# A change to a kernel

A Trainium2 kernel in Tile for eight cores. Each change is traced through the code before it is run; then its result is given, and at the end why.

## The inputs

From the reference program:

~~~python
D_MODEL = 2048
BATCH = 1
SEQ = 256
DEPTH = 2
GRID_W = 64
N_BRANCH = 4
BRANCH_W = D_MODEL // N_BRANCH
SHORT_CONV = 3
HEAD_DIM = 64
N_Q_HEADS = BRANCH_W // HEAD_DIM
N_KV_HEADS = 2
KV_W = N_KV_HEADS * HEAD_DIM
Q_BLOCK = 128
ROPE_THETA = 10000.0
RWKV_N = 64
RWKV_H = BRANCH_W // RWKV_N
DECAY_LORA = 96
ICLR_LORA = 96
LONG_CONV = 31
RMS_EPS = 1e-6
GN_EPS = 64e-5
LN_EPS = 1e-5
SPLIT_SIZES = (
    BRANCH_W, BRANCH_W, BRANCH_W, BRANCH_W,
    BRANCH_W, KV_W, KV_W, BRANCH_W,
    BRANCH_W, BRANCH_W, BRANCH_W, BRANCH_W,
    BRANCH_W, BRANCH_W, BRANCH_W,
    N_BRANCH * D_MODEL,
)
P_IN = 13 * BRANCH_W + 2 * KV_W + N_BRANCH * D_MODEL
kernel_name = "bidir_parallel_hybrid_conv_gqa_rwkv7_conformer"
_first_inputs = setup_float32
_narrow_inputs = setup_float32
~~~

The reference program's inputs, by name, type and shape, before any split over the cores:

~~~text
x: bfloat16 [1, 256, 2048]
norm_g: bfloat16 [2, 2048]
w_in: bfloat16 [2, 2048, 15104]
b_gate: bfloat16 [2, 4, 2048]
conv_a_w: bfloat16 [2, 3, 512]
q_norm_g: bfloat16 [2, 64]
k_norm_g: bfloat16 [2, 64]
w0: bfloat16 [2, 2, 512]
w_lora_a: bfloat16 [2, 2, 2048, 96]
w_lora_b: bfloat16 [2, 2, 96, 512]
a0: bfloat16 [2, 2, 512]
a_lora_a: bfloat16 [2, 2, 2048, 96]
a_lora_b: bfloat16 [2, 2, 96, 512]
mu_rkv: bfloat16 [2, 2, 3, 512]
k_k: bfloat16 [2, 512]
k_a: bfloat16 [2, 512]
r_k: bfloat16 [2, 8, 64]
gn_g: bfloat16 [2, 512]
gn_b: bfloat16 [2, 512]
dw_w: bfloat16 [2, 31, 512]
dw_b: bfloat16 [2, 512]
ln_g: bfloat16 [2, 512]
ln_b: bfloat16 [2, 512]
w_branch: bfloat16 [2, 4, 512, 2048]
w_out: bfloat16 [2, 2048, 2048]
final_norm_g: bfloat16 [2048]
~~~

## The kernel

This version passes the check below. Parts that the changes do not touch are left out, as marked.

~~~python
import numpy as np
import ml_dtypes
from concourse import mybir, bass
A = mybir.AluOpType
AF = mybir.ActivationFunctionType
AX = mybir.AxisListType
BF = mybir.dt.bfloat16
F32 = mybir.dt.float32
I32 = mybir.dt.int32
ALL = ("core_a", "core_b", "hbm")
G8 = [list(range(8))]
OFF = dict(a_bg=0, a_cg=512, a_x=1024, a_z=1536, q=2048, k=2560, v=2688, b_z=2816,
           c_r=3328, c_k=3840, c_v=4352, c_z=4864, d_val=5376, d_gate=5888, d_z=6400, gates=6912)
TILES = [("d_z", None), ("c_r", "c_k"), ("c_v", "c_z"), ("q", "k"), ("v", "b_z"),
         ("a_cg", "a_bg"), ("a_x", "a_z"), ("d_val", "d_gate")]
def input_shard_spec():
    return {
        "w_lora_a": (None, "core_a", None, ("core_b", "hbm")),
        "a_lora_a": (None, "core_a", None, ("core_b", "hbm")),
        "w_lora_b": (None, None, None, ALL),
        "a_lora_b": (None, None, None, ALL),
        "b_gate": (None, None, ALL),
# ... lines 23 to 39 left out
def _consts():
# ... lines 41 to 44 left out
    def add(name, a):
        a = np.asarray(a, np.float32).reshape(128, -1)
        start = sum(x.shape[1] for x in parts)
        cols[name] = (start, a.shape[1])
        parts.append(a)
# ... lines 50 to 53 left out
    add("i64x4", np.tile(e64, (1, 4)))
# ... lines 55 to 61 left out
    col = np.tile(np.arange(64), 4).astype(np.float32)
# ... lines 63 to 89 left out
def kernel(tc, ins, outs):
    nc = tc.nc
    V, S, GP, PE = nc.vector, nc.scalar, nc.gpsimd, nc.tensor
# ... lines 93 to 100 left out
    with es:
        pool = es.enter_context(tc.sbuf_pool(name="sb", bufs=1))
        work = es.enter_context(tc.sbuf_pool(name="wk", bufs=1))
        pj = es.enter_context(tc.psum_pool(name="pj", bufs=2))
        prw = es.enter_context(tc.psum_pool(name="prw", bufs=4))
        pms = es.enter_context(tc.psum_pool(name="pms", bufs=2))
        def bank(which="ms", dt=F32):
            pl = dict(pj=pj, rw=prw, ms=pms)[which]
            return pl.tile([128, 512 if dt == F32 else 1024], dt, name=which + "bank" , tag=which)
        cn = [0]
        def wt(shape, dt, tag, bufs=1):
            cn[0] += 1
            return work.tile(shape, dt, name=f"{tag}_{cn[0]}", tag=tag, bufs=bufs)
        DEP = mybir.DependencyInfo
        YES, NO = mybir.DependencyClass.Sync, mybir.DependencyClass.NoSync
        queue, bulk = [], []
        def after(inst, on, cls=YES):
            tc.add_manual_dep(inst.ins, on.ins.name, DEP(cls, mybir.DependencyReason.DATA), reason="order")
        gate_on = [None]
        def ld(out, in_, depth=None):
# ... lines 121 to 123 left out
            if depth:
                if len(bulk) >= depth:
                    after(i, bulk[-depth])
                bulk.append(i)
# ... lines 128 to 133 left out
        con = pool.tile([128, ncst], BF, name="con")
# ... lines 135 to 138 left out
        ngr = pool.tile([16, 128], BF, name="ngr")
        ld(ngr[:], ins["norm_g"][0].rearrange("(t c) -> t c", t=16))
        ld(x_tok[:, 1], ins["x"][0][128:256, :])
        def C(name):
            st, n = cc[name]
            return con[:, st:st + n]
# ... lines 145 to 149 left out
        conf = pool.tile([128, 256], F32, name="conf")
# ... lines 151 to 153 left out
        prows = [pool.tile([128, 128], BF, name=f"prow{i}") for i in range(2)]
        for t_ in prows:
            GP.memset(t_[:], 0.0)
        PC = {}
        nrow = [0]
        which = [0]
        def prm(key, ap, per, lo=0, hi=128, new=True):
            n = per * 2
            if new:
                for l in range(2):
                    PC[(key, l)] = which[0] * 128 + nrow[0] + l * per
                nrow[0] += n
            r = PC[(key, 0)] % 128
            ld(prows[which[0]][r:r + n, lo:hi], ap)
        WP, WG, WB, WO, LB = [[], []], [{}, {}], [{}, {}], [None, None], [None, None]
        def wcols(l, n):
            w = ins["w_in"][l].rearrange("(k p) c -> p k c", p=128)
            hd = kvh if (n in ("k", "v")) else pid
            return w[:, :, bass.ds(hd * 64 + OFF[n], 64)]
        def load_lora(l, parts=(0, 1, 2)):
            wp = WP[l][0]
            if 0 in parts:
                LB[l] = wt([64, 8, 64], BF, "lb", 2)
                GP.memset(wp[:, :, 88:96], 0.0)
                ld(wp[:, :, 64:88], ins["w_lora_a"][l, 0].rearrange("(k p) c -> p k c", p=128), DEPTH)
            if 1 in parts:
                ld(wp[:, :, 96:120], ins["a_lora_a"][l, 0].rearrange("(k p) c -> p k c", p=128), DEPTH)
            if 2 in parts:
                ld(wp[:, :, 0:64], wcols(l, "d_z"), DEPTH)
        def load_lb(l):
            ld(LB[l][0:24], ins["w_lora_b"][l].rearrange("e (q r) c -> r (e q) c", q=4), DEPTH)
            ld(LB[l][32:56], ins["a_lora_b"][l].rearrange("e (q r) c -> r (e q) c", q=4), DEPTH)
        def load_proj(l, tis, hs=(0, 1)):
            for ti in tis:
                for half, n in enumerate(TILES[ti]):
                    if n is not None and half in hs:
                        ld(WP[l][ti][:, :, half * 64: half * 64 + 64], wcols(l, n), DEPTH)
        def new_proj(l):
            for ti in range(8):
                WP[l].append(wt([128, 16, 128], BF, f"wp{ti}"))
        def load_gates(l, bs):
            w = ins["w_in"][l].rearrange("(k p) c -> p k c", p=128)
            for b in bs:
                WG[l][b] = wt([128, 16, 256], BF, "wg", 4)
                for h in range(2):
                    ld(WG[l][b][:, h * 8:h * 8 + 8], w[:, h * 8:h * 8 + 8, bass.ds(pid * 256 + OFF["gates"] + b * 2048, 256)], DEPTH)
        def load_wb(l):
            for i, pair in enumerate(((0, 1), (3, 2))):
                t = wt([128, 8, 256], BF, f"wb{i}")
                for half, b in enumerate(pair):
                    ld(t[half * 64:half * 64 + 64], ins["w_branch"][l, b].rearrange("(h p) c -> p h c", p=64), DEPTH)
                    WB[l][b] = t[half * 64:half * 64 + 64]
        def load_wo(l):
            WO[l] = wt([128, 16, 256], BF, "wo")
            for h in range(2):
                ld(WO[l][:, h * 8:h * 8 + 8], ins["w_out"][l].rearrange("(k p) c -> p k c", p=128)[:, h * 8:h * 8 + 8], DEPTH)
        DEPTH = None
        new_proj(0)
        x_own = pool.tile([128, 2, 256], BF, name="x_own")
        fgb = pool.tile([128, 256], BF, name="fgb")
# ... lines 214 to 233 left out
        def gl(out, in_):
            GP.dma_start(out=out, in_=in_)
# ... lines 236 to 253 left out
        def rsqrt(v, n, tag):
            y = wt([128, n], F32, tag + "y")
            t = wt([128, n], F32, tag + "t")
            q = wt([128, n], F32, tag + "q")
            V.tensor_scalar(y[:].bitcast(I32), v.bitcast(I32), -0.5, 1597463007.0, A.mult, A.add)
            V.tensor_tensor(t[:], y[:], y[:], A.mult)
            V.tensor_tensor(t[:], t[:], v, A.mult)
            V.tensor_scalar(q[:], t[:], 0.375, -1.25, A.mult, A.add)
            V.tensor_tensor(q[:], q[:], t[:], A.mult)
            V.scalar_tensor_tensor(y[:], q[:], 1.875, y[:], A.add, A.mult)
            return y
        def diag_bc(ps, cols, M=128):
            for o, c in zip(ps, cols):
                dg = wt([128, 128], F32, "dg", 4)
                V.tensor_scalar(dg[:], identf, c, None, A.mult)
                PE.matmul(o, onesf[:, 0:M], dg[:], start=True, stop=True)
        PAT = "R p f -> S p R f"
        def gather(src, dst, stream=None):
            with tc.collective(replica_groups=G8, shared_outs=[dst], sems=1, stream=stream) as k:
                (recv,) = k.sems
                k.remote_dma_broadcast_einops(dst, src, remote_sem=recv, repeat=PAT)
                k.wait_inc(recv, 16, acquire=[dst])
        Rt = [pool.tile([128, 256], F32, name=f"Rt{l}") for l in range(2)]
        def make_R(l, v):
            rx = rsqrt(v, 2, "rx")
            rbp = bank("ms")
            diag_bc([rbp[:, c * 128:(c + 1) * 128] for c in range(2)], [rx[:, 0:1], rx[:, 1:2]])
            S.activation(Rt[l][:], rbp[:, 0:256], AF.Copy)
# ... lines 282 to 284 left out
        NG = pool.tile([128, 16], F32, name="NG")
# ... lines 286 to 305 left out
        PT = pool.tile([128, 256], F32, name="PT")
        def param_cols(i):
            pps = bank("ms", BF)
            PE.transpose(pps[:, 0:128], prows[i][:], ident)
            V.tensor_copy(PT[:, i * 128:(i + 1) * 128], pps[:, 0:128])
        param_cols(0)
        def P(key, n=1, lo=0, hi=128, j=0):
            c = PC[key] + j
            return PT[lo:hi, c:c + n]
        DER = pool.tile([128, 2, 32], F32, name="DER")
        DMK = [pool.tile([128, 3, 128], BF, name=f"dmk{l}") for l in range(2)]
        DMV = [pool.tile([64, 3, 2, 2, 64], BF, name=f"dmv{l}") for l in range(2)]
        DCA = [pool.tile([64, 3, 64], BF, name=f"dca{l}") for l in range(2)]
        DDW = [pool.tile([128, 16, 64], BF, name=f"ddw{l}") for l in range(2)]
        RKB = [pool.tile([128, 2], BF, name=f"rkb{l}") for l in range(2)]
# ... lines 321 to 323 left out
        def D(l, j, lo=0, hi=128):
            return DER[lo:hi, l, j:j + 1]
# ... lines 326 to 340 left out
        def derive_rest(l, F):
            F.tensor_tensor(DDW[l][:, 0:15], i64[:, None, :].to_broadcast([128, 15, 64]), P(("dw", l), 15)[:, :, None].to_broadcast([128, 15, 64]), A.mult)
            F.tensor_scalar(DDW[l][:, 15], i64, P(("dwl", l)), None, A.mult)
            for j in range(3):
                F.tensor_scalar(DCA[l][:, j], i64[0:64], P(("ca", l), 1, 0, 64, j=j), None, A.mult)
            F.tensor_scalar(D(l, 20, 0, 64), P(("ln_g", l), 1, 0, 64), 0.5, None, A.mult)
            F.tensor_scalar(D(l, 21, 0, 64), P(("ln_b", l), 1, 0, 64), 0.5, None, A.mult)
            F.tensor_scalar(DER[:, l, 8:16], P(("bg", l), 8), 0.5, None, A.mult)
            F.tensor_scalar(D(l, 5), P(("gn_b", l)), 2.0, None, A.mult)
# ... lines 350 to 353 left out
        xres = pool.tile([128, 2, 256], F32, name="xres")
        xrg = pool.tile([128, 2, 256], F32, name="xrg")
        xrt = pool.tile([128, 2, 256], F32, name="xrt")
        RKp = pool.tile([128, 258], BF, name="RKp")
        Vp = pool.tile([64, 258], BF, name="Vp")
        CGp = pool.tile([64, 258], BF, name="CGp")
        Up = pool.tile([128, 288], BF, name="Up")
        Cp = pool.tile([128, 2, 129], F32, name="Cp")
        TTF = pool.tile([128, 4, 128], BF, name="TTF")
        for tl in (RKp, Vp, CGp, Up, Cp, TTF):
            GP.memset(tl[:], 0.0)
        EXB = pool.tile([128, 2], F32, name="EXB")
# ... lines 366 to 369 left out
        DEPTH = 3
        HOP = 800
        clock = [17600]
        streams = []
        class Stream:
            def __init__(self, gen, at=None):
                self.gen, self.ready, self.holds, self.next, self.done = gen, clock[0], None, "ms", False
                streams.insert(len(streams) if at is None else at, self)
            def step(self):
                clock[0] = max(clock[0], self.ready)
                try:
                    cost, self.holds, wait, self.next = (tuple(next(self.gen)) + ("ms",))[:4]
                except StopIteration:
                    self.done = True
                    streams.remove(self)
                    return
                self.next = self.holds or self.next
                clock[0] += cost
                self.ready = clock[0] + wait
        def pick(limit):
            for s in streams:
                if s.ready <= min(clock[0], limit) and all(q is s or q.holds != s.next for q in streams):
                    return s
            return None
        def fill(ns):
            end = clock[0] + ns
            while clock[0] < end:
                s = pick(end)
                if s is None:
                    later = [q.ready for q in streams if q.ready < end]
                    if not later:
                        break
                    clock[0] = max(clock[0] + 1, min(later))
                    continue
                s.step()
            clock[0] = max(clock[0], end)
        def drain(*which):
            while any(not w.done for w in which):
                s = pick(1e18)
                if s is None:
                    clock[0] = max(clock[0] + 1, min(q.ready for q in streams))
                    continue
                s.step()
        def warm(ns):
            ps = bank("pj")
            for _ in range(int(ns // 131)):
                PE.matmul(ps[:, 0:256], ident, i64x4, start=True, stop=True)
            clock[0] += ns
        top, bot = slice(0, 64), slice(64, 128)
        halves = (top, bot)
        def ev(h, out, in_):
            if h:
                S.activation(out, in_, AF.Copy)
            else:
                V.tensor_copy(out, in_)
        def q4(ap):
            return ap.rearrange("p (q t) -> p q t", q=4)
        def layer(l, src, mkR=None):
            R = Rt[l]
            arr = {}
            def mulR(out, ps, lo, hi, scale=1.0):
                return V.scalar_tensor_tensor(out, ps, scale, R[lo:hi], A.mult, A.mult)
            def proj(ti, M=128):
                ps = bank("pj")
                for k in KORD:
                    PE.matmul(ps[0:M, 0:256], WP[l][ti][:, k, 0:M], src[:, k], start=(k == KORD[0]), stop=(k == KORD[-1]))
                clock[0] += 2096
                return ps
            def gproj(ti):
                yield until(ti)
                ps = bank("pj")
                for k in range(16):
                    PE.matmul(ps[:, 0:256], WP[l][ti][:, k], src[:, k], start=(k == 0), stop=(k == 15))
                    yield 131, "pj" if k < 15 else None, 0
                return ps
            def silu(zh, tag):
                th = wt([64, 256], BF, tag + "th")
                S.activation(th[:], zh[:], AF.Tanh)
                sg = wt([64, 256], BF, tag + "sg")
                V.scalar_tensor_tensor(sg[:], th[:], 1.0, zh[:], A.add, A.mult)
                return sg
            yDC = wt([128, 256], BF, "yDC")
            yAB = wt([128, 256], BF, "yAB")
            allDC = [None]
            ya = {}
            def branch_d():
                ps = yield from gproj(7)
                dvg = wt([128, 256], BF, "dvg")
                mulR(dvg[:], ps[:, 0:256], 0, 128)
                dth = wt([64, 256], BF, "dth")
                S.activation(dth[:], dvg[64:128], AF.Tanh, scale=0.5)
                V.scalar_tensor_tensor(Up[0:64, 15:271], dth[:], 1.0, dvg[0:64], A.add, A.mult)
                V.tensor_copy(Up[64:128, 14:270], Up[0:64, 15:271])
                dsg = silu(dzh, "dz")
                yield 0, None, 4500
                dps = bank("ms")
                for j in range(16):
                    PE.matmul(dps[0:64, 0:256], DDW[l][:, j], Up[:, 2 * j:2 * j + 256], start=(j == 0), stop=(j == 15))
                    yield 131, "ms" if j < 15 else None, 0
                u32 = wt([64, 256], F32, "u32")
                S.activation(u32[:], dps[0:64, 0:256], AF.Identity, scale=0.5, bias=P(("dw_b", l), 1, 0, 64))
                usq = wt([64, 2, 256], BF, "usq")
                V.tensor_copy(usq[:, 0], u32[:])
                S.activation(usq[:, 1], u32[:], AF.Square)
                yield 0, None, 3000
                sps = bank("ms")
                for c in range(2):
                    for j in range(2):
                        PE.matmul(sps[:, c * 2 + j:c * 2 + j + 1], usq[:, j, c * 128:(c + 1) * 128], ones[0:64, 0:1], start=True, stop=True)
                lst = wt([128, 4], F32, "lst")
                V.tensor_copy(lst[:], sps[:, 0:4])
                lsa = wt([128, 8, 4], F32, "lsa", 2)
                gather(lst[:], lsa[:], "b")
                ls = wt([128, 4], F32, "ls")
                V.tensor_reduce(ls[:], lsa[:].rearrange("p r f -> p f r"), AX.X, A.add)
                lsv = ls[:].rearrange("p (c j) -> p c j", j=2)
                lm = wt([128, 2, 2], F32, "lm")
                V.tensor_scalar(lm[:], lsv, 1.0 / 512, None, A.mult)
                lv_ = wt([128, 2], F32, "lvv")
                V.tensor_tensor(lv_[:], lm[:, :, 0], lm[:, :, 0], A.mult)
                V.scalar_tensor_tensor(lv_[:], lm[:, :, 1], 1e-5, lv_[:], A.add, A.subtract)
                lrs = rsqrt(lv_[:], 2, "ln")
                lmr = wt([128, 2], F32, "lmr")
                V.tensor_tensor(lmr[:], lm[:, :, 0], lrs[:], A.mult)
                yield 200, None, 9000
                lbp = bank("ms")
                diag_bc([lbp[0:64, c * 128:(c + 1) * 128] for c in range(2)] + [lbp[0:64, 256 + c * 128:256 + (c + 1) * 128] for c in range(2)],
                        [lrs[:, 0:1], lrs[:, 1:2], lmr[:, 0:1], lmr[:, 1:2]], 64)
                un = wt([64, 256], F32, "un")
                V.tensor_tensor(un[:], u32[:], lbp[0:64, 0:256], A.mult)
                V.tensor_tensor(un[:], un[:], lbp[0:64, 256:512], A.subtract)
                unh = wt([64, 256], BF, "unh")
                V.tensor_scalar(unh[:], un[:], D(l, 20, 0, 64), D(l, 21, 0, 64), A.mult, A.add)
                usg = silu(unh, "un")
                V.tensor_tensor(yDC[0:64], usg[:], dsg[:], A.mult)
                gather(yDC[0:64], allDC[0][0:64], "b")
                ya[3] = allDC[0][0:64]
                yield 900, None, 5500
            def branch_a():
                ps = yield from gproj(5)
                cb = wt([128, 256], BF, "cb")
                mulR(cb[:], ps[:, 0:256], 0, 128)
                ps = yield from gproj(6)
                ax = wt([64, 256], BF, "ax")
                mulR(ax[:], ps[0:64, 0:256], 0, 64)
                azh = wt([64, 256], BF, "azh")
                mulR(azh[:], ps[64:128, 0:256], 64, 128, 0.5)
                V.tensor_tensor(CGp[:, 1:257], ax[:], cb[0:64], A.mult)
                asg = silu(azh, "az")
                ag = wt([64, 256], BF, "ag")
                V.tensor_tensor(ag[:], cb[64:128], asg[:], A.mult)
                yield 0, None, 4000
                aps = bank("ms")
                for j in range(3):
                    PE.matmul(aps[0:64, 0:256], DCA[l][:, j], CGp[:, j:j + 256], start=(j == 0), stop=(j == 2))
                V.tensor_tensor(yAB[0:64], aps[0:64, 0:256], ag[:], A.mult)
                yield 321, None, 0
            def branch_b():
                ps = yield from gproj(3)
                qk = wt([128, 256], F32, "qk")
                mulR(qk[:], ps[:, 0:256], 0, 128)
                qsq = wt([128, 256], BF, "qsq")
                S.activation(qsq[:], qk[:], AF.Square)
                qg = wt([128, 256], BF, "qg")
                V.tensor_scalar(qg[:], qk[:], P(("qk", l)), None, A.mult)
                t2 = wt([128, 256], F32, "t2")
                V.tensor_tensor(t2[:], qg[:], C("cos"), A.mult)
                ps = yield from gproj(4)
                va = wt([64, 256], BF, "va")
                mulR(va[:], ps[0:64, 0:256], 0, 64)
                bzh = wt([64, 256], BF, "bzh")
                mulR(bzh[:], ps[64:128, 0:256], 64, 128, 0.5)
                qsp = bank("ms")
                for c in range(2):
                    PE.matmul(qsp[:, c * 2:c * 2 + 2], qsq[:, c * 128:(c + 1) * 128], bones, start=True, stop=True)
                qv = wt([128, 4], F32, "qv")
                V.tensor_scalar(qv[:], qsp[:, 0:4], 1.0 / 64, 1e-6, A.mult, A.add)
                qrs = rsqrt(qv[:], 4, "qn")
                rps = bank("ms")
                PE.matmul(rps[:, 0:256], perm, qg[:], start=True, stop=True)
                t1 = wt([128, 256], F32, "t1")
                V.tensor_tensor(t1[:], rps[:, 0:256], C("sin"), A.mult)
                qr = wt([64, 256], BF, "qr")
                V.tensor_tensor(qr[:], t1[0:64], t2[0:64], A.add)
                kr0 = wt([64, 256], F32, "kr0")
                V.tensor_tensor(kr0[:], t1[64:128], t2[64:128], A.add)
                yield 150, None, 2500
                vt = bank("ms", BF)
                for c in range(2):
                    PE.transpose(vt[:, c * 64:(c + 1) * 64], va[:, c * 128:(c + 1) * 128], ident[0:64, 0:64])
                vat = wt([128, 2, 64], BF, "vat")
                S.activation(vat[:], vt[:, 0:128].rearrange("p (c v) -> p c v", c=2), AF.Copy)
                bsg = silu(bzh, "bz")
                yield 100, None, 5000
                kbp = bank("ms")
                diag_bc([kbp[0:64, c * 128:(c + 1) * 128] for c in range(2)], [qrs[:, c * 2 + 1:c * 2 + 2] for c in range(2)], 64)
                kr = wt([64, 256], BF, "kr")
                V.tensor_tensor(kr[:], kbp[0:64, 0:256], kr0[:], A.mult)
                yield 450, None, 2200
                sc = bank("ms")
                for c in range(2):
                    PE.matmul(sc[:, c * 256:(c + 1) * 256], qr[:, c * 128:(c + 1) * 128], kr[:], start=True, stop=True)
                mx = wt([128, 2], F32, "mx")
                V.tensor_reduce(mx[:], sc[:].rearrange("p (c k) -> p c k", c=2), AX.X, A.max)
                q8 = wt([128, 2], F32, "q8")
                qrv = qrs[:].rearrange("p (c j) -> p c j", j=2)[:, :, 0]
                V.tensor_scalar(q8[:], qrv, 0.125, None, A.mult)
                nb = wt([128, 2], F32, "nb")
                V.scalar_tensor_tensor(nb[:], mx[:], -1.0, q8[:], A.mult, A.mult)
                pb = wt([128, 2, 256], BF, "pb")
                psm = wt([128, 2], F32, "psm")
                for c in range(2):
                    S.activation(pb[:, c], sc[:, c * 256:(c + 1) * 256], AF.Exp, scale=q8[:, c:c + 1], bias=nb[:, c:c + 1], accum_out=psm[:, c:c + 1])
                V.reciprocal(psm[:], psm[:])
                for c in range(2):
                    V.tensor_scalar(pb[:, c], pb[:, c], psm[:, c:c + 1], None, A.mult)
                yield 220, None, 6500
                pt = bank("ms", BF)
                for kc in range(2):
                    for c in range(2):
                        PE.transpose(pt[:, kc * 256 + c * 128:kc * 256 + c * 128 + 128], pb[:, c, kc * 128:(kc + 1) * 128], ident)
                ptb = wt([128, 2, 256], BF, "ptb")
                S.activation(ptb[:], pt[:, 0:512].rearrange("p (c q) -> p c q", c=2), AF.Copy)
                yield 220, None, 2200
                ob = bank("ms")
                for kc in range(2):
                    PE.matmul(ob[0:64, 0:256], vat[:, kc], ptb[:, kc], start=(kc == 0), stop=(kc == 1))
                V.tensor_tensor(yAB[64:128], ob[0:64, 0:256], bsg[:], A.mult)
                yield 220, None, 0
            gt, acc = {}, [None]
            def gates(bs):
                for b in bs:
                    yield until(f"g{b}")
                    gt[b] = wt([128, 2, 256], BF, f"gt{b}")
                    for t in range(2):
                        ps = bank("pj")
                        for k in range(16):
                            PE.matmul(ps[:, 0:256], WG[l][b][:, k, t * 128:t * 128 + 128], src[:, k], start=(k == 0), stop=(k == 15))
                            yield 131, "pj" if k < 15 else None, 0, "pj"
                        gz = wt([128, 256], BF, "gz", 2)
                        V.tensor_tensor(gz[:], ps[:, 0:256], R[:], A.mult)
                        S.activation(gt[b][:, t], gz[:], AF.Tanh, scale=0.5, bias=DER[:, l, 8 + b * 2 + t:9 + b * 2 + t])
            def merge(b, bp):
                term = wt([128, 2, 256], BF, "term", 2)
                V.scalar_tensor_tensor(term[:], gt[b][:], 1.0, bp, A.add, A.mult)
                if acc[0] is None:
                    acc[0] = term
                else:
                    a2 = wt([128, 2, 256], BF, "acc", 2)
                    V.tensor_tensor(a2[:], acc[0][:], term[:], A.add)
                    acc[0] = a2
            def products_ab():
                yield until("b")
                while len(gt) < 3:
                    yield 0, None, 500
                bp = [bank("ms"), bank("ms")]
                for t in range(2):
                    for h in range(8):
                        for b in range(2):
                            PE.matmul(bp[b][:, t * 256:(t + 1) * 256], WB[l][b][:, h, t * 128:(t + 1) * 128], ya[b][:, h], start=(h == 0), stop=(h == 7))
                        yield 131, None if t and h == 7 else "ms", 0
                for b in range(2):
                    merge(b, bp[b][:].rearrange("p (t n) -> p t n", t=2))
            def gather_ab():
                while not sa.done:
                    yield 0, None, 500
                allAB = wt([128, 8, 256], BF, "yall0")
                gather(yAB[:], allAB[:], "b")
                ya[0], ya[1] = allAB[0:64], allAB[64:128]
                yield 0, None, 4500
            def chain(*gens):
                for g in gens:
                    yield from g
            with tc.high_priority():
                ps = proj(0, 120)
                if mkR:
                    mkR()
                lor = wt([56, 256], BF, "lor")
                mulR(lor[:], ps[64:120, 0:256], 64, 120)
# ... lines 649 to 659 left out
            load_wb(l)
            load_wo(l)
            if l == 0:
                ld(x_own[:], ins["x"][0][:, bass.ds(pid * 256, 256)].rearrange("(a p) c -> p a c", p=128), DEPTH)
                ld(fgb[:], ins["final_norm_g"][None, :].to_broadcast([128, 256]), DEPTH)
            t_w = clock[0] + (5000 if l == 0 else 1000)
            t_lora = clock[0] + 3500
            for key, d in ((3, 2912), (4, 2912), (7, 3800), (5, 2912), (6, 2912), ("g0", 3180), ("g1", 3180), ("g3", 3180), ("g2", 3180), ("b", 3200)):
                if l and key == 7:
                    t_w = max(t_w, t_lora + 1500)
                t_w += d
                arr[key] = t_w
            def until(key):
                return 0, None, max(0, arr[key] - clock[0]), "ms" if key == "b" else "pj"
            with tc.high_priority():
                ps = proj(1)
                mulR(RKp[:, 1:257], ps[:, 0:256], 0, 128)
                if l == 0:
                    clock[0] = max(clock[0], 23000)
                ps = proj(2)
                mulR(Vp[:, 1:257], ps[0:64, 0:256], 0, 64)
            czh = wt([64, 256], BF, "czh")
            mulR(czh[:], ps[64:128, 0:256], 64, 128, 0.5)
            sb = Stream(chain(branch_b(), gather_ab(), products_ab()))
            sd = Stream(branch_d())
            sa = Stream(branch_a())
            sg = Stream(gates((0, 1, 3, 2)))
            fill(500)
            with tc.high_priority():
                rk2 = [bank("rw"), bank("rw")]
                for j, (lo, hi) in enumerate(((64, 128), (0, 64))):
                    for i, sh in enumerate((1, 0, 2)):
                        PE.matmul(rk2[j][:, 0:256], DMK[l][lo:hi, i], RKp[lo:hi, sh:sh + 256], start=(i == 0), stop=(i == 2))
                k2p, r2p = rk2[0][:, 0:256], rk2[1][:, 0:256]
                KRr = wt([128, 2, 256], BF, "KRr")
                S.activation(KRr[:, 0], k2p, AF.Copy, scale=P(("k_k", l)))
                k2s = wt([128, 256], BF, "k2s")
                V.tensor_copy(k2s[:], k2p)
                S.activation(KRr[:, 1], r2p, AF.Copy)
                vps = bank("rw")
                for c in range(2):
                    for i, sh in enumerate((1, 0, 2)):
                        PE.matmul(vps[:, c * 256:(c + 1) * 256], Vp[:, sh + c * 128:sh + c * 128 + 128],
                                  DMV[l][:, i].rearrange("p k e v -> p (k e v)"), start=(i == 0), stop=(i == 2))
                vtok = wt([128, 2, 2, 2, 64], BF, "vtok")
                S.activation(vtok[:], vps[:].rearrange("p (c k e v) -> p c k e v", c=2, k=2, e=2), AF.Copy)
                vc = vtok[:, :, 1]
                sqk = wt([128, 256], BF, "sqk")
                V.tensor_tensor(sqk[:], KRr[:, 0], KRr[:, 0], A.mult)
            clock[0] += 1000
            fill(600)
# ... lines 711 to 728 left out
            BK = wt([128, 2, 256], BF, "BK")
            KR = wt([128, 2, 256], BF, "KR")
# ... lines 731 to 733 left out
            if clock[0] < t_lora:
                fill(t_lora - clock[0])
            with tc.high_priority():
                lps = [bank("rw"), bank("rw")]
                for s8 in range(8):
                    e = s8 // 4
                    for h2, lo in enumerate((0, 32)):
                        PE.matmul(lps[h2][e * 64:(e + 1) * 64, 0:256], LB[l][lo:lo + 24, s8], lall[lo:lo + 24, s8],
                                  start=(s8 % 4 == 0), stop=(s8 % 4 == 3), skip_group_check=True)
                S.activation(thw[:], lps[0][:, 0:256], AF.Tanh, scale=0.5, bias=D(l, 0))
                S.activation(tha[:], lps[1][:, 0:256], AF.Tanh, scale=0.5, bias=D(l, 1))
                V.tensor_scalar(thw[:], thw[:], -c_e, -c_e, A.mult, A.add)
                for c in range(2):
                    V.tensor_tensor_scan(Cp[:, c, 1:129], ones, thw[:, c * 128:(c + 1) * 128], 0.0, A.mult, A.add)
                S.activation(v3(E3[0:64]), inc(0, 64), AF.Exp, scale=-1.0, bias=EXB[0:64, 1:2])
                S.activation(v3(E3[64:128]), exc(64, 128), AF.Exp, scale=1.0, bias=EXB[64:128, 1:2])
                S.activation(v3(E21[0:64, 0]), exc(0, 64), AF.Exp, scale=1.0, bias=EXB[0:64, 0:1])
                S.activation(v3(E21[64:128, 0]), inc(64, 128), AF.Exp, scale=-1.0, bias=EXB[64:128, 0:1])
                V.tensor_scalar(fk[:, 0], tha[:], D(l, 4), D(l, 4), A.mult, A.add)
                V.tensor_tensor(BKr[:, 0], fk[:, 0], k2s[:], A.mult)
                V.tensor_tensor(BK[:, 0], BKr[:, 0], E3[:], A.mult)
                V.tensor_tensor(KR[:, 0], KRr[:, 0], E21[:, 0], A.mult)
            allDC[0] = wt([128, 8, 256], BF, "lall")
            clock[0] += 1000
            fill(3600)
            AC = wt([128, 2, 2, 64], BF, "AC")
            AO = wt([128, 2, 64], BF, "AO")
            LV = [wt([128, 4, 64], BF, f"lv{i}") for i in range(6)]
            TT = wt([128, 4, 64], BF, "TT", 2)
            with tc.high_priority():
                abA = [bank("rw"), bank("rw")]
                for c in range(2):
                    for e in range(2):
                        lo, hi = e * 64, e * 64 + 64
                        PE.matmul(abA[e][:, c * 128:(c + 1) * 128], BK[lo:hi, 0, c * 128:(c + 1) * 128], KR[lo:hi, 0, c * 128:(c + 1) * 128],
                                  start=True, stop=True)
                av = [t[:, 0:256].rearrange("p (c t) -> p c t", c=2) for t in abA]
                for e in range(2):
                    for hb in range(2):
                        r = halves[hb]
                        V.tensor_tensor(AC[r, e], av[e][r, :, r], n2v[r, e, :, None].to_broadcast([64, 2, 64]), A.mult)
                ACq = AC[:].rearrange("p e c t -> p (e c) t")
                V.tensor_tensor(LV[0][:], ACq, lvm[:, 0], A.mult)
                V.tensor_tensor(TT[:], q4(i64x4), LV[0][:], A.add)
                V.tensor_tensor(LV[1][:], ACq, lvm[:, 1], A.mult)
            for i in range(2, 6):
                V.tensor_tensor(LV[i][:], ACq, lvm[:, i], A.mult)
            for e in range(2):
                r = halves[e]
                V.tensor_tensor(AO[r], av[e][r, :, halves[1 - e]], n2nv[r, e, :, None].to_broadcast([64, 2, 64]), A.mult)
            S.activation(v3(E21[0:64, 1]), inc(0, 64), AF.Exp, scale=1.0, bias=EXB[0:64, 0:1])
            S.activation(v3(E21[64:128, 1]), exc(64, 128), AF.Exp, scale=-1.0, bias=EXB[64:128, 0:1])
            S.activation(fE[:], Cp[:, 0, 128:129], AF.Exp)
            V.tensor_scalar(fk[:, 1], tha[:], D(l, 2), D(l, 3), A.mult, A.add)
            V.tensor_tensor(BKr[:, 1], fk[:, 1], k2s[:], A.mult)
            V.tensor_tensor(BK[:, 1], BKr[:, 1], E3[:], A.mult)
            V.tensor_tensor(KR[:, 1], KRr[:, 1], E21[:, 1], A.mult)
            AT = wt([128, 2, 2, 128], BF, "AT")
            AK = wt([128, 2, 2, 2, 128], BF, "AK")
            bktok = wt([128, 2, 2, 64], BF, "bktok")
            XK = wt([128, 2, 2, 64], BF, "XK")
            X0 = wt([128, 2, 64], BF, "X0")
            A1 = wt([64, 256], F32, "A1")
            B1 = wt([64, 256], F32, "B1")
            def side():
                yield 0, None, 4500
                for e in range(2):
                    r = halves[e]
                    kb = bank("ms")
                    for c in range(2):
                        PE.matmul(kb[:, c * 256:(c + 1) * 256], BK[r, 1, c * 128:(c + 1) * 128], KR[r, :, c * 128:(c + 1) * 128], start=True, stop=True)
                    V.tensor_tensor(AK[:, e], kb[:].rearrange("p (c x t) -> p c x t", c=2, x=2), m2[:, e][:, None].to_broadcast([128, 2, 2, 128]), A.mult)
                    yield 262, None, 1700
                for e in range(2):
                    r = halves[e]
                    rb = bank("ms")
                    for c in range(2):
                        PE.matmul(rb[:, c * 128:(c + 1) * 128], BK[r, 0, c * 128:(c + 1) * 128], KR[r, 1, c * 128:(c + 1) * 128], start=True, stop=True)
                    for c in range(2):
                        V.scalar_tensor_tensor(AT[:, e, c], rb[:, c * 128:(c + 1) * 128], n2[:, c * 2 + e:c * 2 + e + 1], m2[:, e, 1], A.mult, A.mult)
                    yield 131, None, 1500
                for e in range(2):
                    r = halves[e]
                    tps = bank("ms", BF)
                    for j in range(2):
                        PE.transpose(tps[:, j * 64:(j + 1) * 64], BK[r, j, e * 128:e * 128 + 128], ident[r, r])
                    PE.transpose(tps[:, 128:192], KR[r, 0, (1 - e) * 128:(1 - e) * 128 + 128], ident[r, r])
                    V.tensor_scalar(bktok[:, e, 0], tps[:, 0:64], n2[:, e * 3:e * 3 + 1], None, A.mult)
                    S.activation(bktok[:, e, 1], tps[:, 64:128], AF.Copy)
                    S.activation(XK[:, e, 1], tps[:, 128:192], AF.Copy, scale=-1.0)
                    yield 150, None, 1200
                xps = bank("ms")
                for e in range(2):
                    PE.matmul(xps[:, e * 64:(e + 1) * 64], AK[:, e, e, 0], vc[:, e, e], start=True, stop=True)
                    PE.matmul(xps[:, 128 + e * 64:128 + (e + 1) * 64], AK[:, e, 1 - e, 0], vc[:, 1 - e, e], start=True, stop=True)
                V.tensor_scalar(X0[:], xps[:, 0:128].rearrange("p (e v) -> p e v", e=2), -1.0, None, A.mult)
                S.activation(XK[:, :, 0], xps[:, 128:256].rearrange("p (e v) -> p e v", e=2), AF.Copy, scale=-1.0)
            def bonus():
                prod = wt([128, 256], BF, "prod")
                V.tensor_tensor(prod[:], KRr[:, 1], BKr[:, 1], A.mult)
                yield 0, None, 800
                bps = bank("ms")
                for c in range(2):
                    PE.matmul(bps[:, c * 2:c * 2 + 2], prod[:, c * 128:(c + 1) * 128], RKB[l][:], start=True, stop=True)
                bon = wt([128, 4], F32, "bon")
                V.tensor_copy(bon[:], bps[:, 0:4])
                z2 = wt([128, 2, 64], F32, "z2")
                for c in range(2):
                    V.tensor_scalar(z2[:, c], vtok[:, c, 0, 0], bon[:, c * 2:c * 2 + 1], None, A.mult)
                    V.scalar_tensor_tensor(z2[:, c], vtok[:, c, 0, 1], bon[:, c * 2 + 1:c * 2 + 2], z2[:, c], A.mult, A.add)
                csg = silu(czh, "cz")
                V.tensor_scalar(A1[:], csg[:], P(("gn_g", l), 1, 0, 64), None, A.mult)
                yield 50, None, 2500
                bt = bank("ms")
                for c in range(2):
                    PE.transpose(bt[0:64, c * 128:(c + 1) * 128], z2[:, c], identf)
                V.scalar_tensor_tensor(B1[:], bt[0:64, 0:256], D(l, 5, 0, 64), csg[:], A.add, A.mult)
                yield 100, None, 0
            ss_ = Stream(side(), 0)
            sbn = Stream(bonus(), 1)
            fill(2400)
            T = wt([128, 4, 64], BF, "T", 2)
            with tc.high_priority():
                tb = [bank("rw", BF), bank("rw", BF)]
                for q in range(4):
                    for h, r in enumerate(halves):
                        PE.transpose(tb[h][r, q * 64:(q + 1) * 64], TT[r, q], ident[r, r])
                for h, r in enumerate(halves):
                    ev(h, T[r], q4(tb[h][r, 0:256]))
            clock[0] += 250
            for i in range(1, 6):
                z = wt([128, 4, 64], BF, "Z", 2)
                za = [bank("rw"), bank("rw")]
                with tc.high_priority():
                    for h, r in enumerate(halves):
                        PE.matmul(za[h][r, 0:256], ident[r, r], i64x4[r], start=True, stop=False, skip_group_check=True)
                fill(HOP)
                with tc.high_priority():
                    for q in range(4):
                        for h, r in enumerate(halves):
                            PE.matmul(za[h][r, q * 64:(q + 1) * 64], LV[i][r, q], T[r, q], start=False, stop=(q == 3), skip_group_check=True)
                    for h, r in enumerate(halves):
                        ev(h, z[r], q4(za[h][r, 0:256]))
                clock[0] += 200
# ... lines 878 to 892 left out
                T, TT = T2, TT2
                clock[0] += 400
            fill(HOP)
            QX = wt([128, 2, 64], BF, "QX")
# ... lines 897 to 911 left out
            fill(HOP)
            drain(ss_)
            U0 = wt([128, 2, 64], BF, "U0")
            UM = wt([128, 2, 2, 64], BF, "UM")
# ... lines 916 to 929 left out
            GT = wt([128, 128], BF, "GT")
# ... lines 931 to 955 left out
            with tc.high_priority():
# ... lines 957 to 970 left out
                for c in range(2):
                    V.scalar_tensor_tensor(z1[:, c], yv[c][:, 1], rs[:, c * 2 + 1:c * 2 + 2], z0[:, c], A.mult, A.add)
            drain(sbn)
            fill(2600)
            with tc.high_priority():
# ... lines 976 to 979 left out
                V.tensor_tensor(cpre, zt[0:64, 0:256], A1[:], A.mult)
                V.tensor_tensor(yDC[64:128], cpre, B1[:], A.add)
                gather(yDC[64:128], allDC[0][64:128])
            if l == 0:
                derive_rwkv(1, GP)
                derive_rest(1, GP)
                new_proj(1)
                load_lora(1)
                load_proj(1, (1, 2))
                load_lb(1)
                with tc.high_priority():
                    ps = bank("rw", BF)
                    for t in range(2):
                        for a in range(2):
                            PE.transpose(ps[:, t * 256 + a * 128:t * 256 + a * 128 + 128], x_own[:, a, t * 128:(t + 1) * 128], ident)
                    V.tensor_copy(xres[:], ps[:, 0:512].rearrange("p (t n) -> p t n", t=2))
                    for t in range(2):
                        V.tensor_scalar(xrg[:, t], xres[:, t], PT[:, PC["ng1"] + t:PC["ng1"] + t + 1], None, A.mult)
            else:
                ps = bank("rw")
                for c in range(2):
                    for t in range(2):
                        PE.transpose(ps[:, c * 256 + t * 128:c * 256 + (t + 1) * 128], xres[:, t, c * 128:(c + 1) * 128], identf)
                V.tensor_copy(xrt[:], ps[:].rearrange("p (c n) -> p c n", c=2))
            drain(sa, sb, sd, sg)
            mall = wt([128, 2, 8, 256], BF, "mall")
            mg = wt([128, 2, 256], BF, "mg")
            with tc.collective(replica_groups=G8, shared_outs=[mall[:, 0], mall[:, 1]], sems=2) as kx:
                for t in range(2):
                    bp = {3: bank("rw"), 2: bank("rw")}
                    for h in range(8):
                        for b, r in ((3, top), (2, bot)):
                            PE.matmul(bp[b][:, 0:256], WB[l][b][:, h, t * 128:(t + 1) * 128], allDC[0][r, h], start=(h == 0), stop=(h == 7))
                    term = [wt([128, 256], BF, f"termc{i}") for i in range(3)]
                    V.scalar_tensor_tensor(term[0][:], gt[3][:, t], 1.0, bp[3][:, 0:256], A.add, A.mult)
                    V.tensor_tensor(term[1][:], acc[0][:, t], term[0][:], A.add)
                    V.scalar_tensor_tensor(term[2][:], gt[2][:, t], 1.0, bp[2][:, 0:256], A.add, A.mult)
                    V.tensor_tensor(mg[:, t], term[1][:], term[2][:], A.add)
                    kx.remote_dma_broadcast_einops(mall[:, t], mg[:, t], remote_sem=kx.sems[t], repeat=PAT)
                for t in range(2):
                    kx.wait_inc(kx.sems[t], 16, acquire=[mall[:, t]])
            warm(2300)
            return mall
        KORD = tuple(range(16))
        with tc.manual_schedule(engines={mybir.EngineType.PE}):
            mall = layer(0, xT)
            KORD = tuple(range(0, 16, 2)) + tuple(range(1, 16, 2))
            xT = wt([128, 16, 256], BF, "xT")
            xT4 = xT[:].rearrange("p (r t) n -> p r t n", t=2)
# ... lines 1029 to 1091 left out
~~~

## The check

Each version is built for the chip and then run in the instruction-level simulator with its race detector on. The run must end, and the outputs must be finite and agree with the reference within bounds. A version can fail by a data race, a semaphore race, a deadlock, NaN or inf, wrong values, a read of memory that it has not written, or a refusal by the build. The simulator fills memory that was never written with NaN and refuses most reads of bytes that still belong to an earlier tile. Tile gives a tile its slot at its first write; tiles of one tag take their slots in the order in which the code first writes them, while other ready work may be reordered; a deadlock over slots is found when the kernel is built.

## Change 1, to the kernel above

~~~diff
--- before.py
+++ after.py
@@ -461,7 +461,7 @@
                 V.scalar_tensor_tensor(Up[0:64, 15:271], dth[:], 1.0, dvg[0:64], A.add, A.mult)
                 V.tensor_copy(Up[64:128, 14:270], Up[0:64, 15:271])
                 dsg = silu(dzh, "dz")
-                yield 0, None, 4500
+                yield 0, None, 3500
                 dps = bank("ms")
                 for j in range(16):
                     PE.matmul(dps[0:64, 0:256], DDW[l][:, j], Up[:, 2 * j:2 * j + 256], start=(j == 0), stop=(j == 15))
@@ -471,7 +471,7 @@
                 usq = wt([64, 2, 256], BF, "usq")
                 V.tensor_copy(usq[:, 0], u32[:])
                 S.activation(usq[:, 1], u32[:], AF.Square)
-                yield 0, None, 3000
+                yield 0, None, 2200
                 sps = bank("ms")
                 for c in range(2):
                     for j in range(2):
@@ -491,7 +491,7 @@
                 lrs = rsqrt(lv_[:], 2, "ln")
                 lmr = wt([128, 2], F32, "lmr")
                 V.tensor_tensor(lmr[:], lm[:, :, 0], lrs[:], A.mult)
-                yield 200, None, 9000
+                yield 200, None, 13000
                 lbp = bank("ms")
                 diag_bc([lbp[0:64, c * 128:(c + 1) * 128] for c in range(2)] + [lbp[0:64, 256 + c * 128:256 + (c + 1) * 128] for c in range(2)],
                         [lrs[:, 0:1], lrs[:, 1:2], lmr[:, 0:1], lmr[:, 1:2]], 64)
@@ -518,7 +518,7 @@
                 asg = silu(azh, "az")
                 ag = wt([64, 256], BF, "ag")
                 V.tensor_tensor(ag[:], cb[64:128], asg[:], A.mult)
-                yield 0, None, 4000
+                yield 0, None, 2500
                 aps = bank("ms")
                 for j in range(3):
                     PE.matmul(aps[0:64, 0:256], DCA[l][:, j], CGp[:, j:j + 256], start=(j == 0), stop=(j == 2))
@@ -553,19 +553,19 @@
                 V.tensor_tensor(qr[:], t1[0:64], t2[0:64], A.add)
                 kr0 = wt([64, 256], F32, "kr0")
                 V.tensor_tensor(kr0[:], t1[64:128], t2[64:128], A.add)
-                yield 150, None, 2500
+                yield 150, None, 1500
                 vt = bank("ms", BF)
                 for c in range(2):
                     PE.transpose(vt[:, c * 64:(c + 1) * 64], va[:, c * 128:(c + 1) * 128], ident[0:64, 0:64])
                 vat = wt([128, 2, 64], BF, "vat")
                 S.activation(vat[:], vt[:, 0:128].rearrange("p (c v) -> p c v", c=2), AF.Copy)
                 bsg = silu(bzh, "bz")
-                yield 100, None, 5000
+                yield 100, None, 4000
                 kbp = bank("ms")
                 diag_bc([kbp[0:64, c * 128:(c + 1) * 128] for c in range(2)], [qrs[:, c * 2 + 1:c * 2 + 2] for c in range(2)], 64)
                 kr = wt([64, 256], BF, "kr")
                 V.tensor_tensor(kr[:], kbp[0:64, 0:256], kr0[:], A.mult)
-                yield 450, None, 2200
+                yield 450, None, 1500
                 sc = bank("ms")
                 for c in range(2):
                     PE.matmul(sc[:, c * 256:(c + 1) * 256], qr[:, c * 128:(c + 1) * 128], kr[:], start=True, stop=True)
@@ -583,14 +583,14 @@
                 V.reciprocal(psm[:], psm[:])
                 for c in range(2):
                     V.tensor_scalar(pb[:, c], pb[:, c], psm[:, c:c + 1], None, A.mult)
-                yield 220, None, 6500
+                yield 220, None, 4500
                 pt = bank("ms", BF)
                 for kc in range(2):
                     for c in range(2):
                         PE.transpose(pt[:, kc * 256 + c * 128:kc * 256 + c * 128 + 128], pb[:, c, kc * 128:(kc + 1) * 128], ident)
                 ptb = wt([128, 2, 256], BF, "ptb")
                 S.activation(ptb[:], pt[:, 0:512].rearrange("p (c q) -> p c q", c=2), AF.Copy)
-                yield 220, None, 2200
+                yield 220, None, 1500
                 ob = bank("ms")
                 for kc in range(2):
                     PE.matmul(ob[0:64, 0:256], vat[:, kc], ptb[:, kc], start=(kc == 0), stop=(kc == 1))
@@ -620,8 +620,6 @@
                     acc[0] = a2
             def products_ab():
                 yield until("b")
-                while len(gt) < 3:
-                    yield 0, None, 500
                 bp = [bank("ms"), bank("ms")]
                 for t in range(2):
                     for h in range(8):
@@ -681,9 +679,6 @@
             czh = wt([64, 256], BF, "czh")
             mulR(czh[:], ps[64:128, 0:256], 64, 128, 0.5)
             sb = Stream(chain(branch_b(), gather_ab(), products_ab()))
-            sd = Stream(branch_d())
-            sa = Stream(branch_a())
-            sg = Stream(gates((0, 1, 3, 2)))
             fill(500)
             with tc.high_priority():
                 rk2 = [bank("rw"), bank("rw")]
@@ -755,6 +750,8 @@
                 V.tensor_tensor(KR[:, 0], KRr[:, 0], E21[:, 0], A.mult)
             allDC[0] = wt([128, 8, 256], BF, "lall")
             clock[0] += 1000
+            sd = Stream(branch_d(), 0)
+            sa = Stream(branch_a())
             fill(3600)
             AC = wt([128, 2, 2, 64], BF, "AC")
             AO = wt([128, 2, 64], BF, "AO")
@@ -803,7 +800,7 @@
                     for c in range(2):
                         PE.matmul(kb[:, c * 256:(c + 1) * 256], BK[r, 1, c * 128:(c + 1) * 128], KR[r, :, c * 128:(c + 1) * 128], start=True, stop=True)
                     V.tensor_tensor(AK[:, e], kb[:].rearrange("p (c x t) -> p c x t", c=2, x=2), m2[:, e][:, None].to_broadcast([128, 2, 2, 128]), A.mult)
-                    yield 262, None, 1700
+                    yield 262, None, 1000
                 for e in range(2):
                     r = halves[e]
                     rb = bank("ms")
@@ -811,7 +808,7 @@
                         PE.matmul(rb[:, c * 128:(c + 1) * 128], BK[r, 0, c * 128:(c + 1) * 128], KR[r, 1, c * 128:(c + 1) * 128], start=True, stop=True)
                     for c in range(2):
                         V.scalar_tensor_tensor(AT[:, e, c], rb[:, c * 128:(c + 1) * 128], n2[:, c * 2 + e:c * 2 + e + 1], m2[:, e, 1], A.mult, A.mult)
-                    yield 131, None, 1500
+                    yield 131, None, 1000
                 for e in range(2):
                     r = halves[e]
                     tps = bank("ms", BF)
@@ -821,7 +818,7 @@
                     V.tensor_scalar(bktok[:, e, 0], tps[:, 0:64], n2[:, e * 3:e * 3 + 1], None, A.mult)
                     S.activation(bktok[:, e, 1], tps[:, 64:128], AF.Copy)
                     S.activation(XK[:, e, 1], tps[:, 128:192], AF.Copy, scale=-1.0)
-                    yield 150, None, 1200
+                    yield 150, None, 800
                 xps = bank("ms")
                 for e in range(2):
                     PE.matmul(xps[:, e * 64:(e + 1) * 64], AK[:, e, e, 0], vc[:, e, e], start=True, stop=True)
@@ -850,7 +847,8 @@
                 V.scalar_tensor_tensor(B1[:], bt[0:64, 0:256], D(l, 5, 0, 64), csg[:], A.add, A.mult)
                 yield 100, None, 0
             ss_ = Stream(side(), 0)
-            sbn = Stream(bonus(), 1)
+            sbn = Stream(bonus())
+            sg = Stream(gates((0, 1, 3, 2)))
             fill(2400)
             T = wt([128, 4, 64], BF, "T", 2)
             with tc.high_priority():
@@ -1001,7 +999,8 @@
                     for t in range(2):
                         PE.transpose(ps[:, c * 256 + t * 128:c * 256 + (t + 1) * 128], xres[:, t, c * 128:(c + 1) * 128], identf)
                 V.tensor_copy(xrt[:], ps[:].rearrange("p (c n) -> p c n", c=2))
-            drain(sa, sb, sd, sg)
+            drain(sa, sb)
+            drain(sd, sg)
             mall = wt([128, 2, 8, 256], BF, "mall")
             mg = wt([128, 2, 256], BF, "mg")
             with tc.collective(replica_groups=G8, shared_outs=[mall[:, 0], mall[:, 1]], sems=2) as kx:
~~~

### Trace

1. Hunks, in order.
- `branch_d`: waits 4500→3500, 3000→2200, 9000→13000. These are trace-time numbers around "ms" banks.
- `branch_a`: 4000→2500 before `aps`.
- `branch_b`: 2500→1500, 5000→4000, 2200→1500, 6500→4500, 2200→1500 around `vt`, `kbp`, `sc`, `pt`, `ob`.
- `products_ab`: the loop `while len(gt) < 3` goes. It stood before two "ms" banks and reads of `gt[0]`, `gt[1]`.
- Creation of `sd`, `sa`, `sg` after `czh` goes.
- `sd` (index 0) and `sa` are created after `allDC[0] = wt(...)`.
- `side`: waits 1700→1000, 1500→1000, 1200→800.
- `sbn` is appended, and `sg` is created after it.
- `drain(sa, sb, sd, sg)` becomes two drains.

2. What the waits do. `step` only adds them to `self.ready`; no semaphore is made from them. They change the order in which generators emit instructions, and PE, under `manual_schedule`, keeps that order. Data waits still come from tile accesses. For a fixed emission order, a shorter number cannot remove an edge. The remaining question is emission order.

3. Names. `gather_ab` reads `sa.done` as a closure. Is `sa` bound before that runs? `sb` steps in `fill(500)` and `fill(600)`, at most about 1100 ns of work, while `gproj(3)` alone is 16·131 = 2096. Unseen lines 711 to 728 may add a fill, but `branch_b` still holds waits of 1500, 4000, 1500, 4500 and 1500 before `gather_ab`. `sa` is bound just before `fill(3600)`, so the name exists in time. `branch_d` indexes `allDC[0]` only at its end, and `allDC[0]` is now set before `sd` exists.

4. Stream order. After all creations the list is `[ss_, sd, sb, sa, sbn, sg]`. `pick` takes the first ready stream whose bank kind nobody else holds. `sg` is last, so the gates run only where the others wait.

5. Can two streams block each other? A holder has `self.next = self.holds`, so it may always proceed, and none holds both "pj" and "ms". `pick` returning None moves the clock to a later ready time. The drains end.

6. PSUM slots. "ms" has 2 slots, and `products_ab` takes both in one step. Its last yield drops the hold before `merge` is emitted, so `ss_` or `sd` may claim a bank in between. That bank's PE write waits for the merge reads on Vector. Those reads need the product matmuls and `gt`, all earlier in PE order if the gates were emitted first. The same holds for `dps`: its late reader `u32` needs only the earlier conv matmuls. No cycle results, on that condition.

7. That condition is the removed loop. Does anything else ensure that gates 0 and 1 are emitted before `merge`? `gt[b] = wt(...)` is stored before the matmuls, and the two `Tanh` writes come later. A merge emitted first would meet a missing key or an unwritten half. The remaining line is `yield until("b")`, plus the 4500 after `gather_ab`. It is a clock matter.

8. Layer 0, clock relative to c, the value where `t_w` is set. `arr`: 3 at 7912, 4 at 10824, 7 at 14624, 5 at 17536, 6 at 20448, g0 at 23628, g1 at 26808, g3 at 29988, g2 at 33168, b at 36368. Gates 0 and 1 cost 2·32·131 = 8384. The window from g0 to b is 12740, leaving 4356 for main-line clock additions and other streams. By g0, `sd`'s projection and most of `sa`'s are due, and `sd` then sleeps 13000. Layer 0 has room unless the unseen fills are few and backlog is large.

9. Layer 1 is tighter. `t_w = clock[0] + 1000`, so 3 is at 3912, 4 at 6824, 7 at 10624 (the max with `t_lora + 1500` = 5000 has no effect), 5 at 13536, 6 at 16448, g0 at 19628, b at 32368. By hand: `proj(1)` and `proj(2)` reach 4192, the fills and additions reach 7292, `fill(3600)` 10892, `fill(2400)` 13292. `sb` ends its projections near 10300, and `sd` runs `gproj(7)` from 10892 to about 12990.

10. Loop trips of layer 1. If the left-out lines 878 to 892 hold one more HOP, a trip is 800+200+800+400 = 2200, and five end near 24540. In 8000 ns of fills come `sa`'s two projections (4192), `sd`'s conv (2096) and `sps`, the sides (1086) and pieces of `branch_b`. `sg` then begins near 24500. `branch_b` still waits 4500 before `pt` and 1500 before `ob`, ending near 29000. `gather_ab` adds 4500, so products start near 34000, after b. About 9500 ns pass, of which 8384 are needed; main-line additions and about 800 ns of other streams come off.

11. Correction to a possible reading of step 10: products need a further 16·131 = 2096 before `merge`, but `sb` precedes `sg`, so that time gives the gates nothing unless `sb` is blocked. An "ms" holder such as `sd`'s conv has ended; its `lbp` step near 34700 holds nothing. The margin is thin, and it depends on left-out fills and additions (878 to 955). If the loop has no hidden HOP, the final drain starts earlier, where every nanosecond not used by others goes to `sg`, and b at 32368 still holds products back.

12. Split drains. `drain(sa, sb)` picks from all streams, so `sg` and `sd` advance there too. `drain(sd, sg)` finishes before `gt[3]`, `gt[2]` and `allDC[0]` are read. Every write precedes its read.

13. Collectives. Stream "b" carries `lst`, `yAB`, `yDC` gathers in one trace order shared by all cores; the longer 13000 can only put `yAB` earlier relative to `yDC`. Each gather opens its own collective with `sems=1` and has its own `wait_inc(recv, 16, acquire=[dst])`.

14. Engines and operands: no operand is new. GpSimd gets no PSUM access, and tile tags and shapes are unchanged, so no space grows.

15. Weighing. The riskiest access is `merge`'s read of `gt[1]`, guarded now only by `arr["b"]` and the 4500 after the gather. The traced clock puts products about 9500 ns after the gates start in layer 1 against 8384 needed, close but not shown to fall short. Were it to fall short, an unwritten half of `gt[1]` would be read or the key would be missing. Nothing else found fails, so the forecast leans to a pass.

Verdict before the run: it passes the check (chance of passing: 62 in 100).

### Result

The version read memory that it had not written, or went out of bounds.

~~~text
concourse.bass_interp.WorkerFailure: Worker process crashed during simulation: 1 (exit code 1), 2 (exit code 1), 3 (exit code 1), 4 (exit code 1), 5 (exit code 1), 6 (exit code 1), 7 (exit code 1), 8 (exit code 1)
Worker 1 raised RuntimeError: Attempt to read data for sbuf tensor gt1_325_2430 (id: 362) accessed memory that's potentially conflicting with
- gt1_148_1161 (line 113, id: 185)
~~~

## Trying a fix

Step 7 found it: with the `len(gt) < 3` loop removed, `merge(1, ...)` reads layer 1's `gt1_325_2430` before its first `Tanh` is emitted, so its bytes still belong to layer 0's `gt1_148_1161`. Restoring the loop orders merge after gates 0 and 1 by progress, not clock.

~~~diff
--- before.py
+++ after.py
@@ -621,4 +621,6 @@
             def products_ab():
                 yield until("b")
+                while len(gt) < 3:
+                    yield 0, None, 500
                 bp = [bank("ms"), bank("ms")]
                 for t in range(2):
~~~

`gt[3]` is created only after both `Tanh` writes of `gt[0]` and `gt[1]`, so the products follow them in every layer. The loop holds no bank and wakes after 500, so `sg` can advance and `drain(sa, sb)` ends. Later products may meet other "ms" users in a new order; the failed run stopped before layer 1's tail, which could hide a second fault. No tile or space is added, so a pass is likely. Chance of passing: 87 in 100.

The patched version passed the check.

The run confirms that the restored loop removes the refused read; the patched version was not run on a chip. It cures the order. It gives up one part of the change, the loop's deletion, so products wait again until `gt[3]` is stored. "before its first `Tanh` is emitted" is not shown: `merge` reads both halves, and an unwritten second half could be refused too.

## Why change 1 failed

Tile orders accesses as they are traced, so a read traced before the write gets no edge from it. `sg` was already the last stream before the change, and `sb` preceded it in both versions, so the loop was what made the merges wait for gates 0 and 1.

A chip would be harmed too (not run): `merge` would take bytes not yet written by layer 1, likely layer 0's gates.

The trace in hindsight. Step 7 reached the place and said only "a clock matter" was left; step 10 then let a rough clock close it. Step 10 put the end of `branch_b` near 29000, with its waits of 4500 and 1500 still ahead near 24500. From its own 10300, the printed costs and waits sum to 14140 (150+1500, 100+4000, 450+1500, 220+4500, 220+1500), so about 24500 plus 220, if picked promptly; with the gather's 4500, about 29200, before b. Products could then start at b, 32368. With `sg` starting near 24500, that leaves 7868 ns against 8384, already short by the trace's own figures. The 9500 is 34000 less 24500, and that 34000 rounds up 29000 plus 4500, which is 33500, so it rests on the late 29000; left-out fills move these estimates either way. Step 11 rightly gave the gates no credit for the products' time. Step 9 starts `gproj(7)` at 10892, but by its own figures `arr[7]` is 10624, which lies inside `fill(3600)`, so the projection can begin there. Step 12's "Every write precedes its read" holds for the reads of `gt[3]` and `gt[2]` after the drains, but not for the merges that are traced inside them. Step 15 described this fault and still ranked it below a pass. The patched version no longer depends on any of these estimates.

To carry over. When a change deletes a wait on emitted state and leaves only a trace-time clock, check that something still forces every write of each tile to be traced before its read. A dictionary key stored at `wt(...)` is not such proof, so ask which later key, flag or finished stream implies the writes.
